# A change to a kernel

A Trainium2 kernel in Tile for eight cores. Each change is traced through the code before it is run; then its result is given, and at the end why.

## The inputs

From the reference program:

~~~python
D_MODEL = 2048
BATCH = 1
SEQ = 256
DEPTH = 2
N_MIXERS = 2
N_RET_LAYERS = (DEPTH + 1) // 2
N_POOL_LAYERS = DEPTH // 2
EPS = 1e-6
N_RET_HEADS = 8
RET_QK_DIM = D_MODEL
RET_V_DIM = 2 * D_MODEL
RET_HEAD_QK = RET_QK_DIM // N_RET_HEADS
RET_HEAD_V = RET_V_DIM // N_RET_HEADS
RET_GATE_DIM = RET_V_DIM
RET_IN_COLS = 2 * RET_QK_DIM + RET_V_DIM + RET_GATE_DIM
RET_CHUNK = 128
ROPE_BASE = 10000.0
POOL_WIDTH = 2 * D_MODEL
POOL_WINDOWS = (2, 4, 8, 16)
POOL_GROUPS = len(POOL_WINDOWS)
POOL_GROUP_DIM = POOL_WIDTH // POOL_GROUPS
kernel_name = "hybrid_retention_pooling_gated"
_drawn_inputs = setup_float32
def setup_float32(seed: int = 0) -> dict:
    key = jax.random.key(0)
    ks = jax.random.split(key, 13)
    f32 = jnp.float32
    nr, npl = N_RET_LAYERS, N_POOL_LAYERS
    return {
        "x": jax.random.normal(ks[0], (BATCH, SEQ, D_MODEL), f32),
        "ret_norm": 1.0 + 0.05 * jax.random.normal(ks[1], (nr, D_MODEL), f32),
        "ret_w_in": jax.random.normal(ks[2], (nr, D_MODEL, RET_IN_COLS), f32) * D_MODEL ** -0.5,
        "ret_gn": 1.0 + 0.05 * jax.random.normal(ks[3], (nr, RET_V_DIM), f32),
        "ret_w_out": jax.random.normal(ks[4], (nr, RET_V_DIM, D_MODEL), f32) * RET_V_DIM ** -0.5,
        "pool_norm": 1.0 + 0.05 * jax.random.normal(ks[5], (npl, D_MODEL), f32),
        "pool_w_in": jax.random.normal(ks[6], (npl, D_MODEL, 2 * POOL_WIDTH), f32) * D_MODEL ** -0.5,
        "pool_w_grp": jax.random.normal(ks[7], (npl, POOL_GROUPS, POOL_GROUP_DIM, POOL_GROUP_DIM), f32) * POOL_GROUP_DIM ** -0.5,
        "pool_b_grp": 0.01 * jax.random.normal(ks[8], (npl, POOL_GROUPS, POOL_GROUP_DIM), f32),
        "pool_scale": 1.0 + 0.1 * jax.random.normal(ks[9], (npl, POOL_WIDTH), f32),
        "pool_w_out": jax.random.normal(ks[10], (npl, POOL_WIDTH, D_MODEL), f32) * POOL_WIDTH ** -0.5,
        "final_norm": 1.0 + 0.05 * jax.random.normal(ks[11], (D_MODEL,), f32),
    }
def setup_float32(seed=0):
    import zlib
    import numpy as np
    out = dict(_drawn_inputs(seed))
    spreads = {}
    factors = {'pool_b_grp': 8.0}
    for name, (base, spread) in spreads.items():
        noise = np.random.default_rng([zlib.crc32(name.encode()), seed]).standard_normal(out[name].shape)
        drawn = base * np.exp(spread * noise) if base else spread * noise
        out[name] = __import__('jax').numpy.asarray(drawn.astype(out[name].dtype))
    for name, factor in factors.items():
        out[name] = (out[name] * factor).astype(out[name].dtype)
    return out
def setup_inputs():
    return {k: jnp.asarray(v).astype(jnp.bfloat16) for k, v in setup_float32(0).items()}
~~~

## The kernel

This version passes the check below.

~~~python
import numpy as np
import ml_dtypes
import concourse.bass as bass
import concourse.tile as tile
from concourse import mybir
from concourse.libnrt import (
    CoreAddress,
    get_dma_mask_from_physical,
    logical_to_physical_core_id,
)
BF = mybir.dt.bfloat16
F32 = mybir.dt.float32
ALU = mybir.AluOpType
ACTF = mybir.ActivationFunctionType
ET = mybir.EngineType
SYNC = mybir.DependencyInfo(mybir.DependencyClass.Sync, mybir.DependencyReason.DATA)
AX = ("core_a", "core_b", "hbm")
CX = ("core_b", "hbm", "core_a")
D = 2048
S = 256
EPS = 1e-6
def input_shard_spec():
    return {
        "x": (None, None, ("core_b", "hbm")),
        "ret_norm": (None, ("core_b", "hbm")),
        "ret_gn": (None, AX),
        "ret_w_out": (None, None, CX),
        "pool_norm": (None, CX),
        "pool_w_grp": (None, ("core_a", "core_b"), None, "hbm"),
        "pool_b_grp": (None, ("core_a", "core_b"), "hbm"),
        "pool_scale": (None, AX),
        "pool_w_out": (None, None, CX),
        "final_norm": (CX,),
    }
def _rope_tables():
    inv = 10000.0 ** (-np.arange(128, dtype=np.float64) / 128)[:, None]
    hi = inv * (np.arange(16) * 16.0)[None, :]
    lo = inv * np.arange(16.0)[None, :]
    return np.concatenate([np.cos(hi), np.sin(hi), np.cos(lo), np.sin(lo)], axis=1)
def _factor_tables():
    out = np.zeros((8, 128, 128), np.float64)
    out[:, :, 32:96] = _rope_tables()
    j = np.arange(128.0)[:, None]
    for h in range(8):
        lg = np.log1p(-(2.0 ** (-5.0 - h)))
        out[h, :, 0:16] = np.exp((np.arange(16) * 16.0 - j) * lg) / 16.0
        out[h, :, 16:32] = np.exp(np.arange(16.0) * lg)[None, :]
    return out.astype(np.float32)
def _band_tables():
    band = np.zeros((8, 128, 288), ml_dtypes.bfloat16)
    s = np.arange(S)[:, None]
    t = np.arange(S)[None, :]
    for c in range(8):
        w = (2, 4, 8, 16)[c // 2]
        m = ((s <= t) & (s > t - w)) / np.minimum(t + 1, w) - (s == t)
        band[c, :, 0:128] = m[:128, :128]
        band[c, :, 128:256] = m[128:, 128:]
        band[c, :, 256:272] = m[:128, 128:144]
        band[c, :, 272:288] = m[:128, :16] - band[c, :, 0:16].astype(np.float64)
    return band
def _target(arm, r):
    phys = logical_to_physical_core_id(arm.logical - arm.logical % 8 + r, arm.node_id_4)
    ca = CoreAddress.from_physical(phys)
    return dict(
        pid=ca.pnc,
        routing_id=ca.rid,
        dma_engine_mask=get_dma_mask_from_physical(arm.pa.phys, phys),
    )
def kernel(tc, ins, outs):
    nc = tc.nc
    out = outs[0]
    P = 128
    factor_d = nc.inline_tensor(_factor_tables(), name="c_factor")
    band_d = nc.inline_tensor(_band_tables(), name="c_band")
    with (
        tc.sbuf_pool(name="sb", bufs=1) as sb,
        tc.sbuf_pool(name="wt", bufs=1) as wt,
        tc.sbuf_pool(name="mx", bufs=1) as mx,
        tc.psum_pool(name="ps", bufs=2) as ps,
    ):
        def T(shape, dt, name):
            return sb.tile(shape, dt, name=name)
        def W(shape, name, kb):
            return wt.tile(shape, BF, name=name, offset=kb * 1024)
        def M(shape, dt, name, kb):
            return mx.tile(shape, dt, name=name, offset=kb * 1024)
        x_sb = M([P, 2, D // 4], BF, "x_sb", 0)
        xo = T([P, 2, 256], BF, "xo")
        ident = T([P, P], BF, "ident")
        vrows = T([P, P], BF, "vrows")
        vrows2 = T([P, P], BF, "vrows2")
        vec = T([P, 32], F32, "vec")
        rope = T([P, 2, S], F32, "rope")
        decay = T([P, S], F32, "decay")
        factor = T([P, 8, 16], F32, "factor")
        ropet = factor[:, 2:6]
        decayt = factor[:, 0:2]
        ropex = T([P, 2, S], F32, "ropex")
        band = T([P, 288], BF, "band")
        gfin = T([P, 256], BF, "gfin")
        identf = T([P, P], F32, "identf")
        onesf = T([P, P], F32, "onesf")
        onesb = T([P, P], BF, "onesb")
        warm = T([P, 512], BF, "warm")
        mhalf = T([P, 2], F32, "mhalf")
        mhalf2 = T([P, 2], F32, "mhalf2")
        epst = T([P, 1], F32, "epst")
        wqk = W([P, 16, 2, 256], "wqk", 0)
        wv = W([P, 16, 512], "wv", 16)
        wz = W([P, 16, 512], "wz", 32)
        wo1 = W([P, 4, 8, 256], "wo1", 48)
        wu = W([P, 2, 8, 512], "wu", 64)
        wz2 = W([P, 2, 2, 8, 256], "wz2", 16)
        wg = W([P, 2, 4, 512], "wg", 80)
        wo2 = W([P, 4, 8, 256], "wo2", 0)
        xT = [T([P, 2, S], BF, f"xT{c}") for c in range(8)]
        ssx = T([P, 2], F32, "ssx")
        ssxr = T([P, 3, 2], F32, "ssxr")
        og = [T([P, 2, P], BF, f"og{i}") for i in range(4)]
        ogall = [T([P, 8, 2, P], BF, f"ogall{i}") for i in range(4)]
        hg = [T([P, 2, P], BF, "hg0")] + [T([P, P], BF, f"hg{i}") for i in (1, 2)]
        hgT = [T([P, 8, 2, P], BF, "hgT0")] + [T([P, 8, P], BF, f"hgT{i}") for i in (1, 2)]
        ssq_o = T([P, 4], F32, "ssq_o")
        ssq_a = T([P, 8, 4], F32, "ssq_a")
        mix = T([P, 4, S], BF, "mix")
        mixp = T([P, 4, S], BF, "mixp")
        ga = [T([P, S], BF, "ga0")] + [T([P, P], BF, f"ga{t}") for t in range(1, 7)]
        gaall = [T([P, 8, S], BF, "gaall0")] + [T([P, 8, P], BF, f"gaall{t}") for t in range(1, 7)]
        fin = [T([P, 2, 64], F32, f"fin{t}") for t in range(2)]
        finall = [T([P, 2, 8, 64], F32, f"finall{t}") for t in range(2)]
        ssf = [T([P, 2 + t], F32, f"ssf{t}") for t in range(2)]
        ssfall = [T([P, 8, 2 + t], F32, f"ssfall{t}") for t in range(2)]
        nc.vector.memset(vrows[:], 0.0)
        nc.vector.memset(warm[:], 0.0)
        nc.vector.memset(onesf[:], 1.0)
        nc.vector.memset(vrows2[:], 0.0)
        nc.vector.memset(onesb[:], 1.0)
        nc.gpsimd.memset(mhalf[:], -0.5)
        nc.gpsimd.memset(epst[:], EPS)
        nc.gpsimd.affine_select(out=identf[:], in_=onesf[:], pattern=[[-1, P]], compare_op=ALU.is_equal, fill=0.0, base=0, channel_multiplier=1)
        nc.vector.tensor_copy(ident[:], identf[:])
        w_in = ins["ret_w_in"][0].rearrange("(b kt p) c -> p b kt c", p=P, b=4)
        w_in2 = ins["pool_w_in"][0].rearrange("(kt p) c -> p kt c", p=P)
        x3 = ins["x"][0].rearrange("(t p) c -> p t c", p=P)
        queue = []
        def load(dst, src, kb, gate=None, eng=nc.sync):
            ins_ = eng.dma_start(out=dst, in_=src)
            ahead = kb
            for q, n in reversed(queue):
                ahead += n
                if ahead > 1100 and len(queue) > 18:
                    tc.add_manual_dep(ins_.ins, q.ins.name, SYNC, reason="bounded load queue")
                    break
            if gate is not None:
                tc.add_manual_dep(ins_.ins, gate.ins.name, SYNC, reason="exchange goes first")
            queue.append((ins_, kb))
        def load_in(dst, k0, n, c0, cn, kb):
            src = w_in[:, bass.ds(quarter[k0 // 4], 1), k0 % 4:k0 % 4 + n, bass.ds(pid * cn + c0, cn)]
            load(dst, src.rearrange("p o kt c -> p (o kt) c"), kb)
        wo1_v = ins["ret_w_out"][0].rearrange("(r t p) c -> p t r c", p=P, t=4)
        wuz = w_in2.rearrange("p (r a) (two c) -> p a r two c", a=2, two=2)
        wg_v = ins["pool_w_grp"][0, 0].rearrange("(hf kt p) c -> p hf kt c", p=P, hf=2)
        wo2_v = ins["pool_w_out"][0].rearrange("(r t p) c -> p t r c", p=P, t=4)
        def load_x(c0, c1, eng=nc.sync):
            load(x_sb[:, :, c0:c1], x3[:, :, c0:c1], (c1 - c0) // 2, eng=eng)
        def load_qk(k0, n=2, qk=(0, 1)):
            for s in qk:
                load_in(wqk[:, k0:k0 + n, s, :], k0, n, s * D, 256, 64 * n)
        small = [
            (vrows2[16:20, :], ins["ret_gn"][0].rearrange("(k p) -> k p", p=P), 1),
            (vrows2[20:22, :], ins["pool_norm"][0].rearrange("(k p) -> k p", p=P), 1),
            (vrows2[22:26, :], ins["pool_scale"][0].rearrange("(k p) -> k p", p=P), 1),
            (vrows2[26:30, :], ins["pool_b_grp"][0, 0].rearrange("(k p) -> k p", p=P), 1),
        ]
        with tc.manual_schedule(engines={ET.SP, ET.Activation}):
            load_x(0, 256, nc.scalar)
            load_x(256, 512, nc.scalar)
            load(vrows[0:4, :], ins["ret_norm"][0].rearrange("(k p) -> k p", p=P), 4, eng=nc.scalar)
            nc.scalar.activation(out=mhalf2[:], in_=mhalf[:], func=ACTF.Silu)
            pid = nc.sync.partition_id()
            par = pid % 2
            q4 = pid % 4
            quarter = [q4, q4 // 2 * 2 + (1 - par), (q4 + 2) % 4, 3 - q4]
            head = lambda n: bass.ds(pid * n, n)
            load_qk(0, 2, (0,))
            load_qk(0, 4, (1,))
            load_qk(2, 2, (0,))
            def load_v(c):
                load_in(wv[:, c * 2:(c + 1) * 2, :], c * 2, 2, 2 * D, 512, 256)
            for c in range(2):
                load_v(c)
            for k in range(4, 8, 2):
                load_qk(k)
            for c in range(2, 4):
                load_v(c)
            load_qk(8)
            load(factor[:].rearrange("p a b -> p (a b)"), factor_d[bass.ds(pid, 1), :, :].rearrange("o p s -> p (o s)"), 64)
            for k in range(10, 16, 2):
                load_qk(k)
            for c in range(4, 8):
                load_v(c)
                load(*small[c - 4])
        for c in range(8):
            load_in(wz[:, c * 2:(c + 1) * 2, :], c * 2, 2, 4 * D, 512, 256)
            if c == 1:
                load(gfin[:], ins["final_norm"][:].partition_broadcast(P), 64)
        def load_wo1(i, gate=None):
            t, r = i // 2, i % 2 * 4
            load(wo1[:, t, r:r + 4, :], wo1_v[:, t, r:r + 4, :], 256, gate)
        for i in range(6):
            load_wo1(i)
        def load_u(a, gate, c0=0, c1=4):
            for c in range(c0, c1):
                load(wu[:, a, c * 2:(c + 1) * 2, :], wuz[:, a, c * 2:(c + 1) * 2, 0, head(512)], 256, gate)
        def load_u1(r, n, gate):
            load(wu[:, 0, r:r + n, :], wuz[:, 0, r:r + n, 0, head(512)], 128 * n, gate)
        def load_z2(a, h, gate):
            for r in (0, 4):
                load(wz2[:, a, h, r:r + 4, :], wuz[:, a, r:r + 4, 1, bass.ds(pid * 512 + h * 256, 256)], 256, gate)
        def load_rest(gate):
            load(band[:], band_d[bass.ds(pid, 1), :, :].rearrange("o p s -> p (o s)"), 72, gate)
            for hf, idx in ((0, par), (1, 1 - par)):
                for c in range(2):
                    load(wg[:, hf, c * 2:(c + 1) * 2, :], wg_v[:, bass.ds(idx, 1), c * 2:(c + 1) * 2, :].rearrange("p o kt c -> p (o kt) c"), 256, gate)
            load_wo2(0, 2, gate)
        def load_wo2(i0, i1, gate):
            for i in range(i0, i1):
                t, r = i // 2, i % 2 * 4
                load(wo2[:, t, r:r + 4, :], wo2_v[:, t, r:r + 4, :], 256, gate)
        gn_c, pn_c, sc_c, b_c = 16, 20, 22, 26
        def pst(tag, shape, dt=F32, name=None):
            return ps.tile(shape, dt, tag=tag, name=name or tag)
        def rstd(dst, src, n):
            nc.vector.tensor_scalar(out=dst, in0=src, scalar1=1.0 / n, scalar2=EPS, op0=ALU.mult, op1=ALU.add)
            nc.gpsimd.tensor_tensor(out=dst, in0=dst, in1=mhalf[:, 0:dst.shape[-1]], op=ALU.pow)
        shared = [t[:] for t in xT[2:] + [ssxr] + ogall + hgT + [ssq_a] + [mixp] + gaall + finall + ssfall]
        with (
            tc.collective(replica_groups=[list(range(8))], shared_outs=shared, sems=12) as cc,
            tc.manual_schedule(engines={ET.PE, ET.Pool, ET.Activation, ET.DVE, ET.SP}),
        ):
            sems = list(cc.sems)
            own = sems.pop()
            sent = []
            def send(dst, src, sem, pattern="R p f -> S p R f"):
                sent.append(src)
                return cc.remote_dma_broadcast_einops(dst, src, remote_sem=sem, local_sem=own, repeat=pattern)
            past_og, past_hg = [], []
            def bcast(dst, src, pattern="R p f -> S p R f", also=(), sem=None, past=None):
                if sem is None:
                    sem = sems.pop()
                if past is not None:
                    past.append(sem)
                inc = send(dst[:], src[:], sem, pattern)
                for d, s_ in also:
                    inc += send(d[:], s_[:], sem)
                cc.wait_inc(sem, inc, acquire=[dst[:]] + [d[:] for d, _ in also])
            mm = nc.tensor.matmul
            def outer(eng, dst, a, b):
                eng.tensor_tensor(out=dst.rearrange("p (i j) -> p i j", i=16), in0=a.unsqueeze(2).to_broadcast([P, 16, 16]), in1=b.unsqueeze(1).to_broadcast([P, 16, 16]), op=ALU.mult)
            def tables():
                for eng, s, a, b, op in ((nc.gpsimd, 0, 0, 1, ALU.subtract), (nc.vector, 1, 1, 0, ALU.add)):
                    outer(eng, rope[:, s, :], ropet[:, a, :], ropet[:, 2, :])
                    outer(eng, ropex[:, s, :], ropet[:, b, :], ropet[:, 3, :])
                    eng.tensor_tensor(out=rope[:, s, :], in0=rope[:, s, :], in1=ropex[:, s, :], op=op)
            def tables2():
                outer(nc.gpsimd, decay[:], decayt[:, 0, :], decayt[:, 1, :])
                nc.gpsimd.affine_select(out=decay[:, 0:128], in_=decay[:, 0:128], pattern=[[1, P]], compare_op=ALU.is_ge, fill=0.0, base=0, channel_multiplier=-1)
                pid_g = nc.gpsimd.partition_id()
                nc.gpsimd.tensor_copy(xo[:], x_sb[:, :, bass.ds(pid_g // 4 * 256, 256)])
            wps = pst("tp", [P, 512], name="wps")
            for n in (512, 512, 512, 512, 128):
                mm(wps[:, 0:n], lhsT=warm[:, :128], rhs=warm[:, 0:n], start=True, stop=True)
            def spread(r, name):
                dg = T([P, 2, P], BF, name)
                for t in range(2):
                    nc.vector.tensor_scalar(out=dg[:, t, :], in0=identf[:], scalar1=r[:, t:t + 1], scalar2=None, op0=ALU.mult)
                return dg
            def spread_mm(dst, dg):
                mm(dst[:], lhsT=onesb[:], rhs=dg[:].rearrange("p t f -> p (t f)"), start=True, stop=True)
            sqj = T([P, 512], BF, "sqj")
            vps = pst("C", [P, 32], name="vps")
            def vec_mm():
                mm(vps[:, 0:8], lhsT=vrows[:], rhs=ident[:, 0:8], start=True, stop=True)
            def xpose(i, tp):
                for k in range(2):
                    kt = i * 2 + k
                    for t in range(2):
                        nc.tensor.transpose(tp[:, k, t * 128:(t + 1) * 128], x_sb[:, t, kt * 128:(kt + 1) * 128], ident[:])
                if i == 0:
                    vec_mm()
                for k in range(2):
                    kt = i * 2 + k
                    g = (vps if kt < 2 else vec)[:, kt:kt + 1]
                    nc.vector.tensor_scalar(out=xT[i][:, k, :], in0=tp[:, k, :], scalar1=g, scalar2=None, op0=ALU.mult)
                    if kt == 1:
                        nc.vector.tensor_copy(vec[:, 0:8], vps[:, 0:8])
            def xk(kt):
                return xT[kt // 2][:, kt % 2, :]
            qk = [pst("A", [P, 2, S], name=f"qk{h}") for h in range(2)]
            def qk_mm(k0, s):
                for kt in range(k0, k0 + 2):
                    for h in range(2):
                        op = mm(qk[h][:, s, :], lhsT=wqk[:, kt, s, h * 128:(h + 1) * 128], rhs=xk(kt), start=kt == 0 and s == 0, stop=kt == 15, skip_group_check=True)
                return op
            for i in range(2):
                xpose(i, pst("B", [P, 2, S], BF, name=f"xtp{i}"))
            for t in range(2):
                nc.scalar.activation(out=sqj[:], in_=x_sb[:, t, :], func=ACTF.Square, accum_out=ssx[:, t:t + 1])
            qk_mm(0, 0)
            qk_mm(0, 1)
            done = [qk_mm(2, 0), qk_mm(2, 1)]
            vp = [pst("B", [P, 512], name=f"vp{t}") for t in range(2)]
            def v_mm(k0, k1):
                for kt in range(k0, k1):
                    for t in range(2):
                        op = mm(vp[t][:], lhsT=xk(kt)[:, t * 128:(t + 1) * 128], rhs=wv[:, kt, :], start=kt == 0, stop=kt == 15)
                return op
            done += [v_mm(k, k + 1) for k in range(4)]
            gates = {(1, 0): done[0], (2, 1): done[2], (3, 0): done[5]}
            xsem = [sems.pop() for _ in range(4)]
            for arm in tc.SwitchCoreId([ET.Pool], n=128):
                for i in range(1, 4):
                    to = _target(arm, arm.logical % 8 ^ i)
                    n = bin(to["dma_engine_mask"]).count("1")
                    for h in range(2):
                        sem = xsem[h] if i == 1 else xsem[i]
                        op = cc.remote_dma(xT[2 * i + h][:], xT[h][:], remote_sem=sem, local_sem=own, **to)
                        if (i, h) in gates:
                            tc.add_manual_dep(op.ins, gates[i, h].ins.name, SYNC, reason="the next weights go first")
                    if i == 2:
                        for j in range(1, 4):
                            cc.remote_dma(ssxr[:, j - 1, :], ssx[:], remote_sem=xsem[2], local_sem=own, **_target(arm, arm.logical % 8 ^ j))
                cc.wait_inc(xsem[0], n, acquire=[xT[2][:]])
                cc.wait_inc(xsem[1], n, acquire=[xT[3][:]])
                cc.wait_inc(xsem[2], 5 * n, acquire=[xT[4][:], xT[5][:], ssxr[:]])
                cc.wait_inc(xsem[3], 2 * n, acquire=[xT[6][:], xT[7][:]])
                cc.wait_inc(own, 9 * n, acquire_for_writing=[xT[0][:], xT[1][:], ssx[:]], block_collective=True)
            for k0 in range(4, 8, 2):
                for s in range(2):
                    qk_mm(k0, s)
            v_mm(4, 8)
            for k0 in range(8, 16, 2):
                for s in range(2):
                    qk_mm(k0, s)
            r1 = T([P, 2], F32, "r1")
            msx = T([P, 2], F32, "msx")
            epsx = T([P, 2], F32, "epsx")
            nc.vector.tensor_reduce(out=msx[:], in_=ssxr[:].rearrange("p i t -> p t i"), axis=mybir.AxisListType.X, op=ALU.add)
            nc.vector.tensor_tensor(out=msx[:], in0=msx[:], in1=ssx[:], op=ALU.add)
            nc.vector.tensor_scalar(out=msx[:], in0=msx[:], scalar1=1.0 / D, scalar2=EPS, op0=ALU.mult, op1=ALU.add)
            nc.gpsimd.tensor_tensor(out=r1[:], in0=msx[:], in1=mhalf[:], op=ALU.pow)
            nc.vector.tensor_scalar(out=epsx[:], in0=msx[:], scalar1=EPS, scalar2=None, op0=ALU.mult)
            tables()
            cosb = rope[:, 0:1, :].to_broadcast([P, 2, S])
            sinb = rope[:, 1:2, :].to_broadcast([P, 2, S])
            ta = M([P, 2, S], F32, "ta", 8)
            tb = M([P, 2, S], F32, "tb", 10)
            td = M([P, 2, S], F32, "td", 12)
            te = M([P, 2, S], F32, "te", 14)
            rot = [T([P, 2, S], BF, f"rot{h}") for h in range(2)]
            nc.vector.tensor_tensor(out=ta[:], in0=qk[0][:], in1=cosb, op=ALU.mult)
            nc.vector.tensor_tensor(out=td[:], in0=qk[0][:], in1=sinb, op=ALU.mult)
            nc.vector.tensor_tensor(out=tb[:], in0=qk[1][:], in1=sinb, op=ALU.mult)
            nc.vector.tensor_tensor(out=te[:], in0=qk[1][:], in1=cosb, op=ALU.mult)
            nc.vector.tensor_tensor(out=rot[0][:], in0=ta[:], in1=tb[:], op=ALU.subtract)
            nc.vector.tensor_tensor(out=rot[1][:], in0=td[:], in1=te[:], op=ALU.add)
            v_mm(8, 13)
            vps2 = pst("tp", [P, 32], name="vps2")
            mm(vps2[:, 16:30], lhsT=vrows2[:], rhs=ident[:, 16:30], start=True, stop=True)
            nc.vector.tensor_copy(vec[:, 16:30], vps2[:, 16:30])
            tables2()
            v_mm(13, 16)
            zp = [pst("C", [P, 512], name=f"zp{t}") for t in range(2)]
            sz = [T([P, 512], BF, f"sz{t}") for t in range(2)]
            gt = [T([P, 512], BF, f"gt{t}") for t in range(2)]
            def z_mm(t, k0, k1):
                for kt in range(k0, k1):
                    mm(zp[t][:], lhsT=xk(kt)[:, t * 128:(t + 1) * 128], rhs=wz[:, kt, :], start=kt == 0, stop=kt == 15)
            z_mm(0, 0, 2)
            v = [T([P, 512], BF, f"v{t}") for t in range(2)]
            nc.scalar.activation(out=v[0][:], in_=vp[0][:], func=ACTF.Copy, scale=r1[:, 0:1])
            nc.vector.tensor_scalar(out=v[1][:], in0=vp[1][:], scalar1=r1[:, 1:2], scalar2=None, op0=ALU.mult)
            sp = pst("tp", [P, 384], name="sp")
            for h in range(2):
                mm(sp[:, 0:256], lhsT=rot[h][:, 1, 0:128], rhs=rot[h][:, 0, :], start=h == 0, stop=h == 1)
            for h in range(2):
                mm(sp[:, 256:384], lhsT=rot[h][:, 1, 128:256], rhs=rot[h][:, 0, 128:256], start=h == 0, stop=h == 1)
            pm = T([P, 384], BF, "pm")
            nc.vector.scalar_tensor_tensor(out=pm[:, 0:256], in0=sp[:, 0:256], scalar=r1[:, 0:1], in1=decay[:], op0=ALU.mult, op1=ALU.mult)
            nc.vector.scalar_tensor_tensor(out=pm[:, 256:384], in0=sp[:, 256:384], scalar=r1[:, 1:2], in1=decay[:, 0:128], op0=ALU.mult, op1=ALU.mult)
            z_mm(0, 2, 5)
            op_ = [pst("A", [P, 512], name=f"op{t}") for t in range(2)]
            mm(op_[0][:], lhsT=pm[:, 0:128], rhs=v[0][:], start=True, stop=True)
            mm(op_[1][:], lhsT=pm[:, 128:256], rhs=v[0][:], start=True, stop=False)
            mm(op_[1][:], lhsT=pm[:, 256:384], rhs=v[1][:], start=False, stop=True)
            z_mm(0, 5, 16)
            on = [T([P, 512], BF, f"on{t}") for t in range(2)]
            st = [T([P, 6], F32, f"st{t}") for t in range(2)]
            mv = [T([P, 2], F32, f"mv{t}") for t in range(2)]
            rs = [T([P, 1], F32, f"rs{t}") for t in range(2)]
            nmr = T([P, 1], F32, "nmr")
            def ln_stats(t):
                nc.vector.bn_stats(out=st[t][:], in_=op_[t][:])
                nc.vector.bn_aggr(out=mv[t][:], in_=st[t][:])
                nc.vector.tensor_tensor(out=rs[t][:], in0=mv[t][:, 1:2], in1=epsx[:, t:t + 1], op=ALU.add)
                nc.gpsimd.tensor_tensor(out=rs[t][:], in0=rs[t][:], in1=mhalf[:, 0:1], op=ALU.pow)
            ln_stats(0)
            ln_stats(1)
            nc.vector.scalar_tensor_tensor(out=nmr[:], in0=mv[0][:, 0:1], scalar=-1.0, in1=rs[0][:], op0=ALU.mult, op1=ALU.mult)
            nc.scalar.activation(out=on[0][:], in_=op_[0][:], func=ACTF.Identity, scale=rs[0][:], bias=nmr[:])
            nc.vector.tensor_scalar(out=on[1][:], in0=op_[1][:], scalar1=mv[1][:, 0:1], scalar2=rs[1][:], op0=ALU.subtract, op1=ALU.mult)
            def half(c):
                return slice(c * 256, (c + 1) * 256)
            def z_act(t, c):
                nc.scalar.activation(out=sz[t][:, half(c)], in_=zp[t][:, half(c)], func=ACTF.Silu, scale=r1[:, t:t + 1])
                nc.vector.tensor_tensor(out=gt[t][:, half(c)], in0=on[t][:, half(c)], in1=sz[t][:, half(c)], op=ALU.mult)
            def gate(t, c):
                otp = pst("tp", [P, 2, P], BF, name=f"otp{t}{c}")
                i = t * 2 + c
                for j in range(2):
                    nc.tensor.transpose(otp[:, j, :], gt[t][:, (c * 2 + j) * 128:(c * 2 + j + 1) * 128], ident[:])
                for j in range(2):
                    k = gn_c + c * 2 + j
                    op = nc.vector.tensor_scalar(out=og[i][:, j, :], in0=otp[:, j, :], scalar1=vec[:, k:k + 1], scalar2=None, op0=ALU.mult)
                bcast(ogall[i], og[i], "R p j f -> S p R j f", past=past_og)
                return op
            for c in range(2):
                z_act(0, c)
            yp = [pst("B", [P, 256], name="yp0"), pst("B", [P, 128], name="yp1"), pst("A", [P, 128], name="yp2")]
            nc.scalar.copy(out=yp[0][:], in_=xo[:, 0, :])
            for a in range(2):
                nc.scalar.copy(out=yp[1 + a][:], in_=xo[:, 1, a * 128:(a + 1) * 128])
            z_mm(1, 0, 4)
            op = gate(0, 0)
            load(wo1[:, 3, 0:2, :], wo1_v[:, 3, 0:2, :], 128, op)
            z_mm(1, 4, 6)
            op = gate(0, 1)
            load(wo1[:, 3, 2:4, :], wo1_v[:, 3, 2:4, :], 128, op)
            load_wo1(7, op)
            z_mm(1, 6, 16)
            for c in range(2):
                z_act(1, c)
            h1 = [T([P, 256], BF, f"h1_{t}") for t in range(2)]
            hsq = T([P, P], BF, "hsq")
            def y1_mm(y, i, a, n, k0, k1):
                t, c = i // 2, i % 2
                for k in range(k0, k1):
                    j, R = k // 8, k % 8
                    mm(yp[y][:], lhsT=ogall[i][:, R, j, :], rhs=wo1[:, c * 2 + j, R, a:a + n], start=False, stop=c == 1 and k == 15, skip_group_check=True)
            def h1_evac(y):
                t, cols = (0, slice(0, 256)) if y == 0 else (1, slice((y - 1) * 128, y * 128))
                nc.vector.tensor_copy(h1[t][:, cols], yp[y][:])
                for a in range(2) if y == 0 else (y - 1,):
                    src = yp[y][:, a * 128:(a + 1) * 128] if y == 0 else yp[y][:]
                    nc.scalar.activation(out=hsq[:], in_=src, func=ACTF.Square, accum_out=ssq_o[:, t * 2 + a:t * 2 + a + 1])
            def hg_send(y):
                t, cols = (0, (0, 1)) if y == 0 else (1, (y - 1,))
                htp = pst("tp", [P, 2, P], BF, name=f"htp{y}")
                for i, a in enumerate(cols):
                    nc.tensor.transpose(htp[:, i, :], h1[t][:, a * 128:(a + 1) * 128], ident[:])
                for i, a in enumerate(cols):
                    dst = hg[0][:, i, :] if y == 0 else hg[y][:]
                    op = nc.vector.tensor_scalar(out=dst, in0=htp[:, i, :], scalar1=vec[:, pn_c + a:pn_c + a + 1], scalar2=None, op0=ALU.mult)
                bcast(hgT[y], hg[y], "R p a f -> S p R a f" if y == 0 else "R p f -> S p R f", [(ssq_a, ssq_o)] if y == 2 else [], past=past_hg)
                return op
            y1_mm(0, 0, 0, 256, 0, 9)
            gate(1, 0)
            y1_mm(0, 0, 0, 256, 9, 13)
            og_done = gate(1, 1)
            for r in range(3):
                load_u1(r, 1, og_done)
            y1_mm(0, 0, 0, 256, 13, 16)
            y1_mm(0, 1, 0, 256, 0, 16)
            h1_evac(0)
            y1_mm(1, 2, 0, 128, 0, 12)
            op = hg_send(0)
            load_u1(3, 1, op)
            load_u1(4, 1, op)
            y1_mm(1, 2, 0, 128, 12, 16)
            y1_mm(2, 2, 128, 128, 0, 4)
            y1_mm(1, 3, 0, 128, 0, 16)
            h1_evac(1)
            y1_mm(2, 2, 128, 128, 4, 16)
            op = hg_send(1)
            load_u1(5, 1, op)
            load_u(0, op, 3, 4)
            load_z2(0, 0, op)
            y1_mm(2, 3, 128, 128, 0, 16)
            h1_evac(2)
            up = [pst("A", [P, 512], name=f"up{t}") for t in range(2)]
            z2p = [pst("C", [P, 2, S], name=f"z2p{b}") for b in range(2)]
            def owner(j):
                return j % 2 * 4 + j // 2
            def hgk(a, t, j):
                return hgT[0][:, owner(j), a, :] if t == 0 else hgT[1 + a][:, owner(j), :]
            def u_mm(a, t, j0=0, j1=8):
                for j in range(j0, j1):
                    mm(up[t][:], lhsT=hgk(a, t, j), rhs=wu[:, a, j, :], start=a == 0 and j == 0, stop=a == 1 and j == 7)
            def z2_mm(t, a):
                for j in range(8):
                    for h in range(2):
                        mm(z2p[t % 2][:, t // 2, h * 128:(h + 1) * 128], lhsT=wz2[:, a, t // 2, j, (t % 2) * 128:(t % 2 + 1) * 128], rhs=hgk(a, h, j), start=a == 0 and j == 0 and t < 2 and h == 0, stop=a == 1 and j == 7, skip_group_check=True)
            u_mm(0, 0, 0, 4)
            u_mm(0, 1, 0, 4)
            hg_done = hg_send(2)
            load_z2(0, 1, hg_done)
            load_u(1, hg_done)
            load_z2(1, 0, hg_done)
            load_z2(1, 1, hg_done)
            load_rest(hg_done)
            for j in range(4, 8):
                for t in range(2):
                    u_mm(0, t, j, j + 1)
            r2 = T([P, 2], F32, "r2")
            nc.vector.tensor_reduce(out=r2[:], in_=ssq_a[:].rearrange("p r (t a) -> p t r a", a=2), axis=mybir.AxisListType.XY, op=ALU.add)
            rstd(r2[:], r2[:], D)
            dg2 = spread(r2, "dg2")
            for t in range(4):
                z2_mm(t, 0)
            r2p = pst("tp", [P, S], name="r2p")
            spread_mm(r2p, dg2)
            rb2 = T([P, S], F32, "rb2")
            nc.vector.tensor_copy(rb2[:], r2p[:])
            for t in range(2):
                u_mm(1, t)
            u = [T([P, 512], BF, f"u{t}") for t in range(2)]
            nc.scalar.activation(out=u[0][:], in_=up[0][:], func=ACTF.Copy, scale=r2[:, 0:1])
            nc.vector.tensor_scalar(out=u[1][:], in0=up[1][:], scalar1=r2[:, 1:2], scalar2=None, op0=ALU.mult)
            sz2 = [M([P, S], F32, f"sz2_{t}", 8 + t) for t in range(4)]
            def z2_evac(t):
                nc.vector.tensor_tensor(out=sz2[t][:], in0=z2p[t % 2][:, t // 2, :], in1=rb2[:], op=ALU.mult)
            def z2_act(t):
                nc.scalar.activation(out=sz2[t][:], in_=sz2[t][:], func=ACTF.Silu)
                nc.scalar.activation(out=sz2[t][:], in_=sz2[t][:], func=ACTF.Copy, scale=vec[:, sc_c + t:sc_c + t + 1])
            z2_mm(0, 1)
            z2_evac(0)
            z2_act(0)
            mp = [pst("B", [P, 2, S], name=f"mp{b}") for b in range(2)]
            mix_v = mix[:].rearrange("p (h b) s -> p h b s", b=2)
            for b in range(2):
                for hf in range(2):
                    o_ = mp[b][:, hf, :]
                    u_t = [u[i][:, (hf * 2 + b) * 128:(hf * 2 + b + 1) * 128] for i in range(2)]
                    mm(o_[:, 0:128], lhsT=u_t[0], rhs=band[:, 0:128], start=hf == 0, stop=False, skip_group_check=True)
                    mm(o_[:, 0:16], lhsT=u_t[0], rhs=band[:, 272:288], start=False, stop=False, skip_group_check=True)
                    mm(o_[:, 128:144], lhsT=u_t[0], rhs=band[:, 256:272], start=False, stop=False, skip_group_check=True)
                    mm(o_[:, 128:256], lhsT=u_t[1], rhs=band[:, 128:256], start=False, stop=True, skip_group_check=True)
            nc.scalar.copy(out=mix_v[:, :, 0, :], in_=mp[0][:])
            mix_done = nc.vector.tensor_copy(mix_v[:, :, 1, :], mp[1][:])
            z2_mm(1, 1)
            z2_evac(1)
            sem = xsem[0]
            for arm in tc.SwitchCoreId([ET.Pool], n=128):
                r = arm.logical % 8
                to = _target(arm, r ^ 1)
                n = bin(to["dma_engine_mask"]).count("1")
                cc.remote_dma(mixp[:], mix[:], remote_sem=sem, local_sem=own, **to)
                cc.wait_inc(sem, n, acquire=[mixp[:]])
                cc.wait_inc(own, n + len(sent) * nc.gpsimd.remote_dma_broadcast_local_sem_inc, acquire_for_writing=[mix[:]] + sent, block_collective=True)
            sent.clear()
            load_wo2(2, 5, mix_done)
            z2_act(1)
            for t in range(2, 4):
                z2_mm(t, 1)
                z2_evac(t)
                z2_act(t)
            gp = [pst("A" if t < 2 else "tp", [P, S], name=f"gp{t}") for t in range(4)]
            def g_mm(t, hf):
                src = (mix, mixp)[hf]
                for k in range(4):
                    mm(gp[t][:], lhsT=wg[:, hf, k, t * 128:(t + 1) * 128], rhs=src[:, k, :], start=hf == 0 and k == 0, stop=hf == 1 and k == 3, skip_group_check=True)
            def g_act(dst, t, h0, h1):
                return nc.vector.scalar_tensor_tensor(out=dst, in0=gp[t][:, h0 * 128:h1 * 128], scalar=vec[:, b_c + t:b_c + t + 1], in1=sz2[t][:, h0 * 128:h1 * 128], op0=ALU.add, op1=ALU.mult)
            for t in range(4):
                g_mm(t, 0)
                g_mm(t, 1)
                op = g_act(ga[t][:], t, 0, 2 if t == 0 else 1)
                bcast(gaall[t], ga[t], sem=past_og[t])
                if t == 1:
                    for r in (4, 6):
                        load(wo2[:, 2, r:r + 2, :], wo2_v[:, 2, r:r + 2, :], 128, op)
                if t == 2:
                    load_wo2(6, 8, op)
                if t in (1, 2):
                    g_act(ga[3 + t][:], t, 1, 2)
            g_act(ga[6][:], 3, 1, 2)
            for i in range(4, 7):
                bcast(gaall[i], ga[i], sem=xsem[i - 3])
            blocks = [
                (pst("C", [P, 128], name="y2_0"), 0, 0, 128),
                (pst("C", [P, 128], name="y2_1"), 0, 128, 128),
                (pst("B", [P, 128], name="y2_2"), 1, 0, 128),
                (pst("B", [P, 80], name="y2_3"), 1, 128, 80),
                (pst("A", [P, 48], name="y2_4"), 1, 208, 48),
            ]
            for y, t, c0, n in blocks:
                if n == blocks[-1][3]:
                    nc.scalar.activation(out=mhalf2[:, 0:1], in_=epst[:], func=ACTF.Abs_reciprocal_sqrt)
                nc.scalar.copy(out=y[:], in_=h1[t][:, c0:c0 + n])
            def y2_mm(p, b):
                y, t, c0, n = blocks[b]
                for R in range(8):
                    if p == 0:
                        act = gaall[0][:, R, t * 128:(t + 1) * 128]
                    else:
                        act = gaall[p + 3 * t][:, R, :]
                    mm(y[:], lhsT=act, rhs=wo2[:, p, R, c0:c0 + n], start=False, stop=p == 3 and R == 7, skip_group_check=True)
            fsq = T([P, 128], BF, "fsq")
            fsem = [past_hg[0], past_og[0]]
            ssem = [past_hg[1], past_hg[2]]
            finc = [0, 0]
            sinc = [0, 0]
            def square(b):
                y, t, c0, n = blocks[b]
                k = b - 2 * t
                nc.scalar.activation(out=fsq[:, 0:n], in_=y[:], func=ACTF.Square, accum_out=ssf[t][:, k:k + 1])
                if b in (1, 4):
                    sinc[t] = send(ssfall[t][:], ssf[t][:], ssem[t])
            def finish(b):
                y, t, c0, n = blocks[b]
                f = fin[t][:, c0 // 128, c0 % 128 // 2:(c0 % 128 + n) // 2]
                nc.vector.tensor_tensor(out=f.bitcast(BF), in0=y[:], in1=gfin[:, c0:c0 + n], op=ALU.mult)
                dst = finall[t][:, c0 // 128, :, c0 % 128 // 2:(c0 % 128 + n) // 2]
                finc[t] += send(dst, f, fsem[t])
            tot = [T([P, 1], F32, f"tot{t}") for t in range(2)]
            def norm(t):
                cc.wait_inc(ssem[t], sinc[t], acquire=[ssfall[t][:]])
                nc.vector.tensor_reduce(out=tot[t][:], in_=ssfall[t][:], axis=mybir.AxisListType.XY, op=ALU.add)
                nc.scalar.activation(out=tot[t][:], in_=tot[t][:], func=ACTF.Abs_reciprocal_sqrt, scale=1.0 / D, bias=epst[:])
            def ready(t):
                cc.wait_inc(fsem[t], finc[t], acquire=[finall[t][:]])
            ress = {}
            def scaled(t, j0, j1):
                n = j1 - j0
                res = ress[t, j0] = M([P, n, 2, 128], BF, f"res{t}{j0}", 4 * t + j0 // 2)
                fa = finall[t][:].bitcast(BF).rearrange("p c (d q) f -> p q d c f", d=2)[:, j0 // 2:j1 // 2]
                nc.vector.tensor_scalar(out=res[:].rearrange("p (q d) c f -> p q d c f", d=2), in0=fa, scalar1=tot[t][:], scalar2=None, op0=ALU.mult)
            def put(t, j0, j1, queue=nc.sync):
                queue.dma_start(out=out[0, t * 128:(t + 1) * 128, j0 * 256:j1 * 256], in_=ress[t, j0][:].rearrange("p r c f -> p (r c f)"))
            def store(t, j0, j1, queue=nc.sync):
                scaled(t, j0, j1)
                put(t, j0, j1, queue)
            order = [(0, 0), (0, 1), (1, 0), (1, 1), (0, 2), (2, 0), (2, 1), (0, 3), (0, 4), (3, 0), (3, 1)] + [(p, b) for b in (2, 3, 4) for p in (1, 2, 3)]
            for p, b in order:
                y2_mm(p, b)
                if p == 3:
                    if b in (2, 3):
                        finish(b)
                        square(b)
                    else:
                        square(b)
                    if b == 1:
                        finish(0)
                        finish(1)
                        norm(0)
                    if b == 3:
                        ready(0)
                        store(0, 0, 4)
                        scaled(0, 4, 6)
                        put(0, 4, 6)
                    if b == 4:
                        finish(4)
                        scaled(0, 6, 8)
                        put(0, 6, 8)
            norm(1)
            ready(1)
            store(1, 0, 2)
            store(1, 2, 4)
            store(1, 4, 8)
            cc.wait_inc(own, len(sent) * nc.gpsimd.remote_dma_broadcast_local_sem_inc, acquire_for_writing=sent, block_collective=True)
~~~

## The check

Each version is built for the chip and then run in the instruction-level simulator with its race detector on. The run must end, and the outputs must be finite and agree with the reference within bounds. A version can fail by a data race, a semaphore race, a deadlock, NaN or inf, wrong values, a read of memory that it has not written, or a refusal by the build. The simulator fills memory that was never written with NaN and refuses most reads of bytes that still belong to an earlier tile. Tile gives a tile its slot at its first write; tiles of one tag take their slots in the order in which the code first writes them, while other ready work may be reordered; a deadlock over slots is found when the kernel is built. The race detector takes semaphore waits and drains, with what follows from them, as order. Queue order serves between TensorE's matmuls and transposes, except in the row-tile case below; on another engine it does not order a compute instruction's write after an earlier compute instruction's read, whatever the distance. It also counts as data races, when nothing orders them, two engines on one PSUM bank and 32-partition quadrant, reads included; two matmuls from different row tiles of one tiling mode into one bank and quadrant; and two Pool instructions in which different Q7 cores both read or both write the same 16 partitions, the cores being counted from each operand's start partition. A wait on an engine's compute instruction covers its earlier compute instructions. Most reads of SBUF or PSUM bytes last written under another tensor's name are refused, padding included.

## Change 1, to the kernel above

~~~diff
--- before.py
+++ after.py
@@ -98,6 +98,7 @@
         ropex = T([P, 2, S], F32, "ropex")
         band = T([P, 288], BF, "band")
         gfin = T([P, 256], BF, "gfin")
+        grow = T([P, 256], BF, "grow")
         identf = T([P, P], F32, "identf")
         onesf = T([P, P], F32, "onesf")
         onesb = T([P, P], BF, "onesb")
@@ -135,6 +136,7 @@
         nc.vector.memset(onesf[:], 1.0)
         nc.vector.memset(vrows2[:], 0.0)
         nc.vector.memset(onesb[:], 1.0)
+        nc.vector.memset(grow[:], 0.0)
         nc.gpsimd.memset(mhalf[:], -0.5)
         nc.gpsimd.memset(epst[:], EPS)
         nc.gpsimd.affine_select(out=identf[:], in_=onesf[:], pattern=[[-1, P]], compare_op=ALU.is_equal, fill=0.0, base=0, channel_multiplier=1)
@@ -203,7 +205,7 @@
         for c in range(8):
             load_in(wz[:, c * 2:(c + 1) * 2, :], c * 2, 2, 4 * D, 512, 256)
             if c == 1:
-                load(gfin[:], ins["final_norm"][:].partition_broadcast(P), 64)
+                load(grow[0:1, :], ins["final_norm"][:].rearrange("(o f) -> o f", o=1), 1)
         def load_wo1(i, gate=None):
             t, r = i // 2, i % 2 * 4
             load(wo1[:, t, r:r + 4, :], wo1_v[:, t, r:r + 4, :], 256, gate)
@@ -586,6 +588,8 @@
             g_act(ga[6][:], 3, 1, 2)
             for i in range(4, 7):
                 bcast(gaall[i], ga[i], sem=xsem[i - 3])
+            gfp = pst("tp", [P, 256], name="gfp")
+            mm(gfp[:], lhsT=onesb[:], rhs=grow[:], start=True, stop=True)
             blocks = [
                 (pst("C", [P, 128], name="y2_0"), 0, 0, 128),
                 (pst("C", [P, 128], name="y2_1"), 0, 128, 128),
@@ -605,7 +609,8 @@
                     else:
                         act = gaall[p + 3 * t][:, R, :]
                     mm(y[:], lhsT=act, rhs=wo2[:, p, R, c0:c0 + n], start=False, stop=p == 3 and R == 7, skip_group_check=True)
-            fsq = T([P, 128], BF, "fsq")
+            nc.scalar.copy(out=gfin[:], in_=gfp[:])
+            fsq = [T([P, 128], BF, f"fsq{b}") for b in range(5)]
             fsem = [past_hg[0], past_og[0]]
             ssem = [past_hg[1], past_hg[2]]
             finc = [0, 0]
@@ -613,7 +618,7 @@
             def square(b):
                 y, t, c0, n = blocks[b]
                 k = b - 2 * t
-                nc.scalar.activation(out=fsq[:, 0:n], in_=y[:], func=ACTF.Square, accum_out=ssf[t][:, k:k + 1])
+                nc.scalar.activation(out=fsq[b][:, 0:n], in_=y[:], func=ACTF.Square, accum_out=ssf[t][:, k:k + 1])
                 if b in (1, 4):
                     sinc[t] = send(ssfall[t][:], ssf[t][:], ssem[t])
             def finish(b):
~~~

### Trace

1. Hunks in order.
 - `grow` added: [128, 256] BF in pool `sb`, 512 B per partition.
 - `nc.vector.memset(grow[:], 0.0)` added among the opening DVE memsets.
 - The `gfin` broadcast DMA becomes a one-row DMA into `grow[0:1, :]`; queue weight 64 becomes 1.
 - `gfp` added under tag `tp`, [128, 256] F32, written by one matmul of `onesb` and `grow`.
 - `nc.scalar.copy(out=gfin[:], in_=gfp[:])` added; `fsq` becomes five tiles `fsq0..4`.
 - `square` writes `fsq[b][:, 0:n]`.

2. Is every byte of `grow` written before the matmul reads it? The memset covers 128 partitions x 256 columns, and the DMA replaces row 0. Both name `grow`, so the DMA waits for the memset and the matmul waits for the DMA. The memset stands before the load in the code. No NaN enters.

3. Are the DMA shapes equal? `final_norm` is sharded by CX over eight cores: 2048/8 = 256 elements. `rearrange("(o f) -> o f", o=1)` gives [1, 256], the shape of `grow[0:1, :]`. Both are BF, so the SP queue casts nothing. Closed.

4. What value does the matmul form? out[m, f] = sum over p of onesb[p, m] * grow[p, f] = 1 * final_norm[f] + 127 zeros. `onesb` is set by `nc.vector.memset(onesb[:], 1.0)` and never rewritten. The sum is an exact bf16 value held in fp32, and the ACT copy back to BF loses nothing. `gfin[:, c0:c0+n]` on all partitions equals the old broadcast. K = M = 128 and N = 256 fit; 1024 B is half a bank.

5. Can the new `tp` slot deadlock? Four tags at two banks each fill the eight banks. `tp` is first written in the order ..., `r2p`, `gp[2]`, `gp[3]`, `gfp`. `gfp` needs `gp[2]` released: its readers are `g_act(ga[2])` and `g_act(ga[5])`, at t = 2. Those DVE instructions precede the matmul in code and need `g_mm(2, 0)`, `g_mm(2, 1)` and `sz2[2]`, all earlier. No DVE instruction ahead of them waits for `gfp`. No later `tp` tile exists. If the slot of `gp[3]` served instead, `g_act(ga[6])` is also earlier. No cycle.

6. Does `start=True` on `gfp` damage a seeded accumulator? Blocks `y2_0..4` are seeded by `nc.scalar.copy` and continued with `start=False`, so their has_written bits must be set. The Trainium skill's PSUM page says that a first matmul clears bits only in its own 2 KiB bank. `gfp` sits in a `tp` bank; the y blocks use C, C, B, B, A. The tenants before them wrote those columns by matmul: `z2p` all 512, `mp` all 512, `gp[0]`/`gp[1]` 256. Their bits stay as before.

7. Could ACT and PE meet in the `gfp` bank? The copy reads after the matmul completes, through the tile dependency, and no later PE write enters a `tp` bank. DVE's last reads of the old tenant precede the matmul through the release. No collision.

8. Where does the copy stand on ACT, and can it block? It follows the five seeding copies. Those wait for `z2p`, `mp` and `gp[0..1]` releases, none of which depends on `gfin`. The first `y2_mm` on PE comes after the `gfp` matmul, and PE does not need the `gfin` copy either. `finish(0)` on DVE is the first `gfin` reader; it is later in code, so it waits for ACT. Copying PSUM to SBUF is legal on ACT.

9. Does the queue weight change ordering? In `load`, a weight of 1 makes the `ahead` sum smaller, so some loads depend on an entry further back. Each target is still an earlier SP DMA, so no cycle forms. At most 63 KB more is in flight. Tile's own dependencies, not this bound, protect the overlaid weights at `wz2` and `wo2`.

10. Is `fsq` consistent? b runs 0..4, with n = 128, 128, 128, 80, 48, each within 128 columns. Five distinct names, no reader. `square` takes `accum_out` as before, with k = b - 2t: 0, 1 for t = 0 and 0, 1, 2 for t = 1. The `ssf` columns are all written.

11. Does space hold? Growth is 512 + 4 * 256 = 1536 B. `wt` ends at 88 KiB (`wg` at 80 + 8) and `mx` at 16 KiB. `sb` adds up to about 96 KiB: `xT` 8, `ogall` 16, `hgT` 8, `gaall` 16, `finall` 8 and roughly 40 for the rest. About 200 KiB stands against 208, more than 5 KiB clear.

12. Are exchanges touched? No semaphore is added or removed; `sent`, `finc` and `sinc` count the same sends. Shared tiles shift addresses equally on all cores.

13. No fault was found. The riskiest access is the `start=True` matmul beside the seeded y banks; `gfp = pst("tp", ...)` closes it, because no y block uses `tp`. The forecast is a pass.

Verdict before the run: it passes the check (chance of passing: 93 in 100).

### Result

The version passed the check.

## Why change 1 passed

A near version read memory that it had not written, or went out of bounds:

~~~text
concourse.bass_interp.WorkerFailure: Worker process crashed during simulation: 1 (exit code 1), 2 (exit code 1), 3 (exit code 1), 4 (exit code 1), 6 (exit code 1), 7 (exit code 1), 8 (exit code 1)
Worker 1 raised RuntimeError: Attempt to read data for sbuf tensor grow_118 (id: 18) accessed memory that's partially uninitialized
(The other workers' errors are in this exception's `raised`, and on stderr.)
~~~

From that version to this one:

~~~diff
--- before.py
+++ after.py
@@ -137,4 +137,5 @@
         nc.vector.memset(vrows2[:], 0.0)
         nc.vector.memset(onesb[:], 1.0)
+        nc.vector.memset(grow[:], 0.0)
         nc.gpsimd.memset(mhalf[:], -0.5)
         nc.gpsimd.memset(epst[:], EPS)
@@ -205,5 +206,5 @@
             load_in(wz[:, c * 2:(c + 1) * 2, :], c * 2, 2, 4 * D, 512, 256)
             if c == 1:
-                load(grow[0:97:32, :], ins["final_norm"][:].rearrange("(o f) -> o f", o=1).to_broadcast([4, 256]), 1)
+                load(grow[0:1, :], ins["final_norm"][:].rearrange("(o f) -> o f", o=1), 1)
         def load_wo1(i, gate=None):
             t, r = i // 2, i % 2 * 4
@@ -370,5 +371,4 @@
             mm(vps2[:, 16:30], lhsT=vrows2[:], rhs=ident[:, 16:30], start=True, stop=True)
             nc.vector.tensor_copy(vec[:, 16:30], vps2[:, 16:30])
-            nc.vector.stream_shuffle(gfin[:], grow[:], [0] * 32)
             tables2()
             v_mm(13, 16)
@@ -589,4 +589,6 @@
             for i in range(4, 7):
                 bcast(gaall[i], ga[i], sem=xsem[i - 3])
+            gfp = pst("tp", [P, 256], name="gfp")
+            mm(gfp[:], lhsT=onesb[:], rhs=grow[:], start=True, stop=True)
             blocks = [
                 (pst("C", [P, 128], name="y2_0"), 0, 0, 128),
@@ -608,5 +610,6 @@
                         act = gaall[p + 3 * t][:, R, :]
                     mm(y[:], lhsT=act, rhs=wo2[:, p, R, c0:c0 + n], start=False, stop=p == 3 and R == 7, skip_group_check=True)
-            fsq = T([P, 128], BF, "fsq")
+            nc.scalar.copy(out=gfin[:], in_=gfp[:])
+            fsq = [T([P, 128], BF, f"fsq{b}") for b in range(5)]
             fsem = [past_hg[0], past_og[0]]
             ssem = [past_hg[1], past_hg[2]]
@@ -616,5 +619,5 @@
                 y, t, c0, n = blocks[b]
                 k = b - 2 * t
-                nc.scalar.activation(out=fsq[:, 0:n], in_=y[:], func=ACTF.Square, accum_out=ssf[t][:, k:k + 1])
+                nc.scalar.activation(out=fsq[b][:, 0:n], in_=y[:], func=ACTF.Square, accum_out=ssf[t][:, k:k + 1])
                 if b in (1, 4):
                     sinc[t] = send(ssfall[t][:], ssf[t][:], ssem[t])
~~~

The change most easily breaks at `mm(gfp[:], lhsT=onesb[:], rhs=grow[:], start=True, stop=True)`. It reads all 128 partitions of `grow`, while `load(grow[0:1, :], ...)` fills only one. `nc.vector.memset(grow[:], 0.0)` writes the other 127, so the matmul adds zeros to one row times one, and every partition gets `final_norm`.

The near version shows what the memset prevents. It loaded four rows, `grow[0:97:32, :]` (partitions 0, 32, 64, 96), had no memset, and ran `nc.vector.stream_shuffle(gfin[:], grow[:], [0] * 32)` over the whole tile. The message names `grow_118` as partially uninitialized. It does not name the reader, but the shuffle is the only instruction of that version that reads `grow`. The deciding rule, from the check and the message, is that for most reads an operand counts as read in full. The new matmul over a one-row load without the memset is not run.

The second risk is `start=True` beside PSUM blocks seeded by `nc.scalar.copy`. The PSUM skill page limits the cleared bits to the bank written. `gfp` is under `tp`, the five y blocks under `C`, `B` and `A`, so their bits stay set. The matmul reuses the bank of `gp[2]`, whose readers stand earlier in the code.

The trace in hindsight. The forecast was right. Step 2 decided it, by memset plus row load covering `grow`; steps 4 to 6 closed the value, slot and has_written risks.

Step 9 is false in "some loads depend on an entry further back". Recounted, no target moves: `wz` chunk 2 reaches 1346 before and 1283 now at the same `wv` chunk 6; chunk 3 reaches 1345 and 1282 at `wv` chunk 7; chunk 4 reaches 1344 and 1281 at `wz` chunk 0; chunk 5 reaches 1344 and 1281 at `wz` chunk 1; the row load reaches 1347 and 1284 at `wv` chunk 5. Chunk 6 passes 1100 before it meets the changed entry.

The space total of step 11 recounts to about 200 KiB. The pass settles the builder's acceptance of the slots and space.

To carry over. When a broadcast load is replaced by a partial-row load plus an on-chip spread, check that every partition the spreading instruction reads is written first, and that a `start=True` matmul used for it lies outside banks holding open or seeded accumulations.
